# A change to a kernel

A Trainium2 kernel in Tile. Each change is traced through the code before it is run; then its result is given, and at the end why.

## The inputs

From the reference program:

~~~python
D_MODEL = 1024
BATCH = 1
SEQ = 2048
DEPTH = 2
DEC_BATCH = 1
DEC_SEQ = 32
PAST_LEN = 512
CHUNK = 64
HEAD_DIM = 64
ATTN_SCALE = HEAD_DIM ** -0.5
POOL_WINDOWS = (2, 4, 8, 16)
N_POOL_GROUPS = 4
C_POOL = D_MODEL // 2
POOL_GROUP = C_POOL // N_POOL_GROUPS
POOL_PAD = 15
SWA_HEADS = (D_MODEL // 2) // HEAD_DIM
SWA_KV_HEADS = 2
SWA_REP = SWA_HEADS // SWA_KV_HEADS
WINDOW = 128
SWA_NB = WINDOW // CHUNK
MIX_AB = C_POOL + SWA_HEADS * HEAD_DIM
AB_IN = MIX_AB + 2 * SWA_KV_HEADS * HEAD_DIM + MIX_AB
FOX_HEADS = D_MODEL // HEAD_DIM
MIX_C = FOX_HEADS * HEAD_DIM
C_IN = 4 * MIX_C + FOX_HEADS
QBLK = 128
FORGET_BIAS_INIT = 3.0
NORM_EPS = 1e-6
NEG_INF = -1e30
F32 = jnp.float32
kernel_name = 'chunk_causal_pool_swa_fox_hybrid_step'
_drawn_inputs = setup_inputs
def setup_inputs(seed: int = 0) -> dict:
    key = jax.random.key(seed)
    ks = jax.random.split(key, 24)
    nrm = lambda i, shape: jax.random.normal(ks[i], shape, F32)
    return {
        'x_prompt': nrm(0, (BATCH, SEQ, D_MODEL)),
        'x_sample': nrm(1, (DEC_BATCH, DEC_SEQ, D_MODEL)),
        'state_pool': nrm(2, (DEC_BATCH, POOL_PAD, C_POOL)),
        'cache_swa_k': nrm(3, (DEC_BATCH, WINDOW, SWA_KV_HEADS, HEAD_DIM)),
        'cache_swa_v': nrm(4, (DEC_BATCH, WINDOW, SWA_KV_HEADS, HEAD_DIM)),
        'cache_fox_k': nrm(5, (DEC_BATCH, PAST_LEN, FOX_HEADS, HEAD_DIM)),
        'cache_fox_v': nrm(6, (DEC_BATCH, PAST_LEN, FOX_HEADS, HEAD_DIM)),
        'cache_fox_logf': jax.nn.log_sigmoid(FORGET_BIAS_INIT + nrm(7, (DEC_BATCH, PAST_LEN, FOX_HEADS))),
        'norm0_g': 1.0 + 0.02 * nrm(8, (D_MODEL,)),
        'w_in0': nrm(9, (D_MODEL, AB_IN)) * D_MODEL ** -0.5,
        'w_pool': nrm(10, (N_POOL_GROUPS, POOL_GROUP, POOL_GROUP)) * POOL_GROUP ** -0.5,
        'pool_scale': 1.0 + 0.1 * nrm(11, (C_POOL,)),
        'swa_qn_g': 1.0 + 0.02 * nrm(12, (HEAD_DIM,)),
        'swa_kn_g': 1.0 + 0.02 * nrm(13, (HEAD_DIM,)),
        'swa_sinks': 0.5 * nrm(14, (SWA_HEADS,)),
        'w_out0': nrm(15, (MIX_AB, D_MODEL)) * MIX_AB ** -0.5,
        'norm1_g': 1.0 + 0.02 * nrm(16, (D_MODEL,)),
        'w_in1': nrm(17, (D_MODEL, C_IN)) * D_MODEL ** -0.5,
        'b_forget': FORGET_BIAS_INIT + 0.5 * nrm(18, (FOX_HEADS,)),
        'fox_qn_g': 1.0 + 0.02 * nrm(19, (HEAD_DIM,)),
        'fox_kn_g': 1.0 + 0.02 * nrm(20, (HEAD_DIM,)),
        'w_out1': nrm(21, (MIX_C, D_MODEL)) * MIX_C ** -0.5,
    }
def setup_inputs(seed=0):
    import zlib
    import numpy as np
    out = dict(_drawn_inputs(seed))
    spreads = {}
    factors = {'cache_fox_logf': 12.244,
     'norm0_g': 2.927,
     'swa_qn_g': 8.0,
     'swa_kn_g': 2.806,
     'swa_sinks': 64.0,
     'norm1_g': 2.798,
     'fox_qn_g': 8.0,
     'fox_kn_g': 2.944}
    for name, (base, spread) in spreads.items():
        noise = np.random.default_rng([zlib.crc32(name.encode()), seed]).standard_normal(out[name].shape)
        drawn = base * np.exp(spread * noise) if base else spread * noise
        out[name] = __import__('jax').numpy.asarray(drawn.astype(out[name].dtype))
    for name, factor in factors.items():
        out[name] = (out[name] * factor).astype(out[name].dtype)
    return out
~~~

## The kernel

This version passes the check below. Parts that the changes do not touch are left out, as marked.

~~~python
from contextlib import ExitStack, nullcontext
import concourse.bass as bass
import concourse.tile as tile
from concourse import mybir
from concourse.masks import make_identity
from concourse._compat import with_exitstack
F32 = mybir.dt.float32
F32R = mybir.dt.float32r
I32 = mybir.dt.int32
BF16 = mybir.dt.bfloat16
AF = mybir.ActivationFunctionType
ALU = mybir.AluOpType
AX = mybir.AxisListType
PSUM = bass.MemoryType.PSUM
P = 128
D = 1024
KT = D // P
NTOK = 2048
NS = 32
NALL = NTOK + NS
NT = NTOK // P
PIECES = ((0, 256), (256, 384), (640, 384), (1024, 384), (1408, 384), (1792, 288))
TCH = 384
NTC = len(PIECES)
HD = 64
PAST = 512
WIN = 128
EPS = 1e-6
BIG = 1e30
# ... lines 30 to 35 stand in the diff
def hybrid_step_kernel(ctx: ExitStack, tc: tile.TileContext, *args):
    nc = tc.nc
    (x_prompt, x_sample, state_pool, cache_swa_k, cache_swa_v, cache_fox_k, cache_fox_v, cache_fox_logf,
     norm0_g, w_in0, w_pool, pool_scale, swa_qn_g, swa_kn_g, swa_sinks, w_out0,
     norm1_g, w_in1, b_forget, fox_qn_g, fox_kn_g, w_out1,
     yp, ys, pool_p, pool_s, swk_p, swv_p, swk_s, swv_s, fk_p, fv_p, fl_p, fk_s, fv_s, fl_s) = args
    xp = x_prompt.rearrange("o t d -> (o t) d")
    xs = x_sample.rearrange("o t d -> (o t) d")
    ypo = yp.rearrange("o t d -> (o t) d")
    yso = ys.rearrange("o t d -> (o t) d")
    fkp = fk_p.rearrange("o t h d -> (o t) (h d)")
    fvp = fv_p.rearrange("o t h d -> (o t) (h d)")
    fks = fk_s.rearrange("o t h d -> (o t) (h d)")
    fvs = fv_s.rearrange("o t h d -> (o t) (h d)")
    def pool_of(**kw):
        return tc.tile_pool(reuse_waits="tile", **kw)
    def dram(shape, name):
        return tc.dram_tile(shape, F32, name=name)
    q0 = dram([NS, 512], "q0")
    k0 = dram([NS, 128], "k0")
    v0 = dram([NS, 128], "v0")
    qT0 = dram([8, 2, HD, NTOK], "qT0")
    kT0 = dram([2, 2, HD, NTOK], "kT0")
    vH0 = dram([NTOK, 2, 2 * HD], "vH0")
    m0T = dram([512, NALL], "m0T")
    sg0T = dram([512, NALL], "sg0T")
    x1 = dram([NALL, D], "x1")
    h1T = dram([D, NALL], "h1T")
# ... lines 64 to 75 stand in the diff
    def ctile(shape, name, dt=F32):
        return const.tile(shape, dt, name=name, tag=name)
    def load_bcast(vec, n, name):
        t = ctile([P, n], name)
        nc.gpsimd.dma_start(t, vec.unsqueeze(0).to_broadcast([P, n]))
        return t
    g0c = ctile([P, KT], "g0c")
    g1c = ctile([P, KT], "g1c")
    for t, g in ((g0c, norm0_g), (g1c, norm1_g)):
        nc.sync.dma_start(t, g.rearrange("(k p) -> p k", p=P))
    ident = ctile([P, P], "ident")
    make_identity(nc, ident)
# ... lines 88 to 99 stand in the diff
    gkf = load_bcast(fox_kn_g, HD, "gkf")
    for t in (gqs, gqf):
        nc.vector.tensor_scalar_mul(t, t, -(HD ** -0.5))
    nsink = load_bcast(swa_sinks, 8, "nsink")
    nc.vector.tensor_scalar_mul(nsink, nsink, -1.0)
    bfb = load_bcast(b_forget, 16, "bfb")
    psc = ctile([P, 4], "psc")
    nc.gpsimd.dma_start(psc, pool_scale.rearrange("(g c) -> c g", c=P))
    def rstd_of(ss, np_, n, count):
        v = small.tile([P, n], F32, name="rv", tag=f"rv{n}")[:np_]
        r = small.tile([P, n], F32, name="rr", tag=f"rr{n}")[:np_]
        t = small.tile([P, n], F32, name="rt", tag=f"rt{n}")[:np_]
        nc.vector.tensor_scalar(out=v, in0=ss, scalar1=1.0 / count, scalar2=EPS, op0=ALU.mult, op1=ALU.add)
        nc.scalar.activation(r, v, AF.Sqrt)
        nc.vector.reciprocal(r, r)
        nc.vector.tensor_tensor(out=t, in0=r, in1=r, op=ALU.mult)
        nc.vector.scalar_tensor_tensor(out=t, in0=t, scalar=-0.5, in1=v, op0=ALU.mult, op1=ALU.mult)
        nc.vector.scalar_tensor_tensor(out=r, in0=t, scalar=1.5, in1=r, op0=ALU.add, op1=ALU.mult)
# ... lines 118 to 126 left out
        for _ in range(3):
# ... lines 128 to 132 left out
    def split(hi, lo, src, eng_hi, eng_lo):
        if eng_hi is nc.scalar:
            nc.scalar.copy(hi, src)
        else:
            eng_hi.tensor_copy(hi, src)
        eng_lo.tensor_tensor(out=lo, in0=src, in1=f32(hi), op=ALU.subtract)
    pending = []
    def store(dst, src, eng=None):
        pending.append((dst, src, eng or nc.sync))
    def flush(n=0):
        while len(pending) > n:
            dst, src, eng = pending.pop(0)
            eng.dma_start(dst, src)
    class Proj:
# ... lines 147 to 186 left out
        def load(self, srcT):
            with pool_of(name="hload", bufs=3) as lp:
                for c0, n in [(c0, P) for c0 in range(0, NTOK, P)] + [(NTOK, NS)]:
                    st = lp.tile([P, KT, P], F32, name="hst", tag="hst")[:, :, :n]
                    nc.sync.dma_start(st, srcT[:, c0:c0 + n].rearrange("(k p) t -> p k t", p=P))
                    hi = self.at(0, c0, n)
                    lo = self.at(1, c0, n)
                    split(hi, lo, st, nc.scalar, nc.vector)
                    if c0 == NTOK:
                        nc.scalar.copy(self.hs[:, :, 0:NS], f32(hi))
                        nc.scalar.copy(self.hs[:, :, NS:2 * NS], f32(lo))
        def weights(self, cols, fast=False):
# ... lines 199 to 201 left out
            for k in range(KT):
                st = self.wp.tile([P, self.cw], F32, name="wst", tag="wst", bufs=3)[:, :width]
# ... lines 204 to 214 left out
        def prefetch(self, plan, fast=False):
            self.plan = [list(c) for c in plan]
            self.ahead = self.weights(self.plan.pop(0), fast)
        def next_weights(self):
            cur = self.ahead
# ... lines 220 to 250 left out
        def col_chunk(self, whi, wlo, c, tch):
# ... lines 252 to 255 left out
            for kt in range(KT):
                for a, b in ((whi, hi), (whi, lo), (wlo, hi)):
                    nc.tensor.matmul(ps, a[:, kt, c:c + P], b[:, kt, :], start=(i == 0), stop=(i == 3 * KT - 1))
# ... lines 259 to 264 left out
        def head_norm(self, src, np_, nh, gB, eng):
            sq = self.ev.tile([P, self.nh, HD], F32, name="sq", tag="sq", bufs=1)[:np_, :nh]
            nc.scalar.activation(sq, src, AF.Square)
            ss = small.tile([P, 8], F32, name="ssh", tag="ssh")[:np_, :nh]
            nc.vector.tensor_reduce(out=ss, in_=sq, axis=AX.X, op=ALU.add)
            r = rstd_of(ss, np_, nh, HD)
            o = self.ev.tile([P, self.nh, HD], F32, name="hno", tag="hno", bufs=self.hb)[:np_, :nh]
            nc.vector.tensor_tensor(out=o, in0=src, in1=r.unsqueeze(2).to_broadcast([np_, nh, HD]), op=ALU.mult)
            eng.tensor_tensor(out=o, in0=o, in1=gB[:np_].unsqueeze(1).to_broadcast([np_, nh, HD]), op=ALU.mult)
# ... lines 274 to 280 stand in the diff
                nc.tensor.transpose(pt[:, hp, t * P:(t + 1) * P], o[:, t, hp * P:(hp + 1) * P], ident)
        hl = ev.tile([P, 2, npair, 2 * P], F32R, name="qhl", tag="qhl", bufs=npair)
# ... lines 283 to 289 stand in the diff
        pj = Proj(es, w_in0, g0c, "a", CW, "left")
        pj.pt = es.enter_context(pool_of(name="apt", bufs=2, space=PSUM))
        pj.pm = es.enter_context(pool_of(name="apm", bufs=4, space=PSUM))
        ev_es = ExitStack()
        pj.ev = ev_es.enter_context(pool_of(name="ae", bufs=2))
        wpl_hi = pj.hp.tile([P, 4, P], F32R, name="wpl_hi", tag="wpl_hi")
        wpl_lo = pj.hp.tile([P, 4, P], F32R, name="wpl_lo", tag="wpl_lo")
        spT = pj.hp.tile([P, 4, PAD], F32, name="spT", tag="spT")
        invc = pj.hp.tile([P, PAD], F32, name="invc", tag="invc")
        pj.prefetch([[(1024, 256)]] + [[(512 + c * CW, CW)] for c in range(2)]
# ... lines 300 to 302 left out
        pj.nh = 4
        def turn0(o, t0, h0, npair, dstT, ev):
            pt = (pj.pm.tile([P, 512], F32, name="pm", tag="pm") if npair == 1 else
                  pj.pt.tile([P, KT, P], F32, name="hps", tag="hps").rearrange("p k t -> p (k t)")[:, 0:512])
            turn(pt, ev, o, t0, h0, npair, dstT)
        def ev_kv_full(ps, t0, per):
# ... lines 309 to 315 left out
            oo = o.rearrange("p (t h) d -> p t (h d)", t=2)
# ... lines 317 to 322 left out
        def ev_kv_s(so):
            o = pj.head_norm(so[:, 0:128].rearrange("p (h d) -> p h d", d=HD), NS, 2, gks, nc.gpsimd)
            oo = o.rearrange("p h d -> p (h d)")
# ... lines 326 to 332 left out
        with pool_of(name="plw", bufs=1) as plw:
# ... lines 334 to 346 left out
        pj.ev = ev_es.enter_context(pool_of(name="aq", bufs=2))
        pj.hb = 2
        pj.nh = 8
        for qc in range(2):
            c0 = qc * CW
            def ev_q(ps, t0, per, c0=c0):
                o = pj.head_norm(ps.rearrange("p t (h d) -> p (t h) d", d=HD), P, 8, gqs, nc.gpsimd)
                oo = o.rearrange("p (t h) d -> p t (h d)", t=per)
# ... lines 355 to 369 left out
        bias = smp.tile([P, 8, 2 * P], F32, name="bias", tag="bias")
        with pool_of(name="rel", bufs=1) as wk:
# ... lines 372 to 394 left out
        with pool_of(name="sprep", bufs=1) as wk:
# ... lines 396 to 415 left out
                    sg = pg.tile([P, TCH], F32, name="sg", tag="sg")[:, :n]
# ... lines 417 to 430 left out
                ext = pe.tile([P, PAD + TCH], F32, name="ext", tag="ext")
# ... lines 432 to 438 left out
                sg = pg.tile([P, TCH], F32, name="sg", tag="sg")[:, :nall]
# ... lines 440 to 471 left out
                        po = pe.tile([PAD, P], F32, name="po", tag="po", bufs=1)
# ... lines 473 to 489 left out
        for kt in range(KT):
            st = wl.tile([P, D], F32, name="xr", tag="xr")
# ... lines 492 to 494 left out
        for half in range(2):
            cs = slice(half * 512, (half + 1) * 512)
            ps = pp.tile([P, 512], F32, name="po", tag="po")
# ... lines 498 to 515 left out
    with ExitStack() as es:
# ... lines 517 to 519 left out
        wk = es.enter_context(pool_of(name="b2", bufs=2))
# ... lines 521 to 524 left out
        p_t = es.enter_context(pool_of(name="bpt", bufs=2, space=PSUM))
        p_s = es.enter_context(pool_of(name="bps", bufs=2, space=PSUM))
        p_a = es.enter_context(pool_of(name="bpa", bufs=2, space=PSUM))
        p_o = es.enter_context(pool_of(name="bpo", bufs=2, space=PSUM))
# ... lines 529 to 546 left out
                o.qs = ld.tile([P, 8, P], F32R, name="qs", tag="qs")
# ... lines 548 to 561 left out
            pr = wk.tile([P, 8, 256], F32, name="pr", tag="pr")[:nq, :, :nk]
            mn = small.tile([P, 8], F32, name="mn", tag="mn")[:nq]
            sm = small.tile([P, 8], F32, name="sm", tag="sm")[:nq]
            es_ = small.tile([P, 8], F32, name="es_", tag="es_")[:nq]
            for h2 in range(4):
                ps = p_s.tile([P, 2, 256], F32, name="ps", tag="ps")[:nq, :, :nk]
# ... lines 568 to 586 left out
            sg = wm.tile([P, 4, P], F32, name="sg", tag="sg")[:, :, :nq]
# ... lines 588 to 599 left out
            mix = wm.tile([P, 4, P], F32, name="mix", tag="mix")[:, :, :nq]
            for g in range(2):
                pa = p_a.tile([P, 4, P], F32, name="pa", tag="pa")[:, :, :nq]
                off = 0
                for bi, (nb, vv) in enumerate(o.blocks):
                    pt = p_t.tile([P, 4, P], F32, name="pt", tag="pt")[:nb, :, :nq]
                    for j in range(4):
                        nc.tensor.transpose(pt[:, j, :], o.pr[:, 4 * g + j, off:off + nb], ident[:nq, :nq])
                    ph = wm.tile([P, 4, P], F32R, name="ph", tag="ph")[:nb, :, :nq]
                    pl = wm.tile([P, 4, P], F32R, name="pl", tag="pl")[:nb, :, :nq]
# ... lines 610 to 621 left out
        wo = [bp.tile([P, 2, D], F32R, name=f"wo{kt}", tag=f"wo{kt}") for kt in range(KT)]
        def stage_out(o):
            o.xr = xr = wx.tile([P, D], F32, name="xr", tag="xr")[:o.nq]
            nc.sync.dma_start(xr, xp[o.r0:o.r0 + P, :] if o.t < NT else xs)
            out_proj(p_o, wl, o.lhs, wo, xr, x1[o.r0:o.r0 + o.nq, :], o.nq, nc.scalar if o.t == NT - 1 else nc.sync)
        def stage_norm(o):
# ... lines 628 to 634 left out
            for g in range(2):
                pt = p_t.tile([P, 4, P], F32, name="pt", tag="pt")[:, :, :n]
                for j in range(4):
                    kt = 4 * g + j
# ... lines 639 to 643 left out
        order = [NT] + list(range(NT))
        stages = (stage_load, stage_scores, stage_values, stage_out, stage_norm)
        def step(n):
# ... lines 647 to 659 left out
    mhs = late.tile([P, KT, 2 * NS], F32R, name="mhs", tag="mhs")
    with ExitStack() as es:
        pj = Proj(es, w_in1, g1c, "c", CW + 16, "right")
        p_t = es.enter_context(pool_of(name="ept", bufs=1, space=PSUM))
        p_a = es.enter_context(pool_of(name="epa", bufs=1, space=PSUM))
        pj.pm = es.enter_context(pool_of(name="cpm", bufs=4, space=PSUM))
        p_s = es.enter_context(pool_of(name="eps", bufs=1, space=PSUM))
# ... lines 667 to 670 left out
        pj.ev = ev_es.enter_context(pool_of(name="ce", bufs=2))
# ... lines 672 to 674 left out
        for qc in range(4):
# ... lines 676 to 695 left out
        with pool_of(name="lf", bufs=1) as lf:
            upper = lf.tile([P, P], F32, name="upper", tag="upper")
            nc.vector.memset(upper, 1.0)
            nc.gpsimd.affine_select(out=upper, in_=upper, pattern=[[1, P]], compare_op=ALU.is_ge, fill=0.0,
                                    base=0, channel_multiplier=-1)
# ... lines 701 to 721 left out
            def running_sums(src_h, nt, dst, tag):
                n = 16 * nt
                flat = src_h.rearrange("p h t -> p (h t)")
                pcs = p_s.tile([P, 2, 512], F32, name="pss", tag="pss")
                pc, ptot = (pcs[:, i, :n].rearrange("p (h t) -> p h t", h=16) for i in range(2))
                nc.tensor.matmul(pc.rearrange("p h t -> p (h t)"), upper, flat, start=True, stop=True)
                nc.tensor.matmul(ptot.rearrange("p h t -> p (h t)"), ones, flat, start=True, stop=True)
                off = lf.tile([P, 16, nt], F32, name="off", tag="off")
                nc.vector.memset(off[:, :, 0:1], 0.0)
                for t in range(1, nt):
                    nc.vector.tensor_tensor(out=off[:, :, t:t + 1], in0=ptot[:, :, t - 1:t], in1=off[:, :, t - 1:t],
                                            op=ALU.add)
                nc.vector.tensor_tensor(out=off, in0=pc, in1=off, op=ALU.add)
                fo = off.rearrange("p h t -> p (h t)")
                for j in range(0, n, P):
                    m = min(P, n - j)
                    ptr = p_t.tile([P, 512], F32, name="pt", tag="pt")[:m, :P]
# ... lines 739 to 748 stand in the diff
            nc.vector.memset(lsh, 0.0)
# ... lines 750 to 762 stand in the diff
                    if out_p is not None:
                        store(rows(out_p[:, c0:c0 + CW], t0, per), oo)
                    pj.turns(lambda f=turn1: f(oo, t0))
                def ev_q_s(so):
                    o = pj.head_norm(so.rearrange("p (h d) -> p h d", d=HD), NS, 4, gB, nc.gpsimd)
                    oo = o.rearrange("p h d -> p (h d)")
                    nc.sync.dma_start(dst[:, c0:c0 + CW], oo)
                    if out_s is not None:
                        nc.sync.dma_start(out_s[:, c0:c0 + CW], oo)
                pj.token_major([(base + c0, CW)], ev_q, ev_q_s)
# ... lines 773 to 777 left out
        pe = es.enter_context(pool_of(name="cpe", bufs=2, side="right"))
        NK = PAST + NS
        wk = es.enter_context(pool_of(name="e2", bufs=1))
        oT = wk.tile([P, 8, NS], F32, name="oT", tag="oT")
        eye2 = wk.tile([NS, 2 * NS], BF16, name="eye2", tag="eye2")
        for hh in range(2):
# ... lines 784 to 787 left out
        def sample_pair(hp):
# ... lines 789 to 793 left out
            cb = wk.tile([2 * NS, NK], F32, name="cbs", tag="cbs")
# ... lines 795 to 823 left out
            mn = small.tile([2 * NS, 1], F32, name="mns", tag="mns")
            rs = small.tile([2 * NS, 1], F32, name="rss", tag="rss")
            pr = wk.tile([2 * NS, 5 * P], F32, name="prs", tag="prs")
# ... lines 827 to 835 left out
            pt = p_t.tile([P, 512], F32, name="pt", tag="pt")[:, :10 * NS].rearrange("p (b q) -> p b q", b=5)
            for b in range(5):
                nc.tensor.transpose(pt[:, b, :], pr[:, b * P:(b + 1) * P], ident[:2 * NS, :2 * NS])
            ph = wk.tile([P, 5, 2 * NS], F32R, name="phs", tag="phs")
            pl = wk.tile([P, 5, 2 * NS], F32R, name="pls", tag="pls")
            split(ph, pl, pt, nc.scalar, nc.vector)
            yield
            pa = p_a.tile([2 * NS, P], F32, name="pas", tag="pas")
# ... lines 844 to 846 left out
            op = wk.tile([2 * NS, P], F32, name="ops", tag="ops")
            nc.vector.tensor_scalar_mul(op, pa, rs[:, 0:1])
            yield
            pt = p_t.tile([P, 512], F32, name="pt", tag="pt")
# ... lines 851 to 857 left out
        for gc in range(4):
            if gc:
                whi, wlo = pj.next_weights()
            for tch in range(NTC):
                for cc in range(2):
                    r0 = gc * CW + cc * P
                    ps = first if unit == 0 else pj.col_chunk(whi, wlo, cc * P, tch)
                    c0, n = PIECES[tch]
                    sg = pe.tile([P, TCH], F32, name="sg", tag="sg", bufs=3)[:, :n]
                    nc.scalar.activation(sg, ps, AF.Tanh, scale=0.5)
                    nc.vector.scalar_tensor_tensor(out=sg, in0=sg, scalar=1.0, in1=ps, op0=ALU.add, op1=ALU.mult)
                    flush()
                    store(sg1T[r0:r0 + P, c0:c0 + n], sg, nc.scalar if gc == 3 else nc.sync)
                    if tch == NTC - 1:
                        t = pe.tile([P, NS], F32, name="sgs", tag="sgs", bufs=8)
                        nc.vector.tensor_copy(t, sg[:, n - NS:])
                        sgs.append(t)
                    if unit % 4 == 0 and unit < 32:
                        flight.append(sample_pair(unit // 4))
                    flight = [g for g in flight if next(g, 0) is None]
                    unit += 1
        flush()
        while flight:
            flight = [g for g in flight if next(g, 0) is None]
        for hp in range(8):
# ... lines 883 to 1080 stand in the diff
_OUTS = [((1, 2048, 1024), 'float32'), ((1, 32, 1024), 'float32'), ((1, 15, 512), 'float32'),
         ((1, 15, 512), 'float32'), ((1, 128, 2, 64), 'float32'), ((1, 128, 2, 64), 'float32'),
         ((1, 128, 2, 64), 'float32'), ((1, 128, 2, 64), 'float32'), ((1, 2048, 16, 64), 'float32'),
         ((1, 2048, 16, 64), 'float32'), ((1, 2048, 16), 'float32'), ((1, 32, 16, 64), 'float32'),
         ((1, 32, 16, 64), 'float32'), ((1, 32, 16), 'float32')]
def kernel(**inputs):
# ... lines 1087 to 1089 left out
    from concourse import mybir as _mybir
    from concourse.bass_utils import run_bass_kernel_spmd as _run
    nc = _bacc.Bacc("TRN2", target_bir_lowering=False, num_devices=1)
    arrays, args = {}, []
    for name in _INS:
        a = _np.ascontiguousarray(inputs[name])
        arrays[f"in_{name}_dram"] = a
        args.append(nc.dram_tensor(f"in_{name}_dram", a.shape, _mybir.dt.from_np(a.dtype), kind="ExternalInput").ap())
    for i, (shape, dtype) in enumerate(_OUTS):
        dt = _mybir.dt.from_np(_np.dtype(dtype))
        args.append(nc.dram_tensor(f"out_{i}_dram", shape, dt, kind="ExternalOutput").ap())
# ... lines 1101 to 1104 left out
~~~

## The check

Each version is built for the chip and then run in the instruction-level simulator with its race detector on. The run must end, and the outputs must be finite and agree with the reference within bounds. A version can fail by a data race, a semaphore race, a deadlock, NaN or inf, wrong values, a read of memory that it has not written, or a refusal by the build. The simulator fills memory that was never written with NaN and refuses most reads of bytes that still belong to an earlier tile. Tile gives a tile its slot at its first write; tiles of one tag take their slots in the order in which the code first writes them, while other ready work may be reordered; a deadlock over slots is found when the kernel is built.

## Change 1, to the kernel above

~~~diff
--- before.py
+++ after.py
@@ -30,6 +30,8 @@
 WINDOWS = (2, 4, 8, 16)
 PAD = 15
 CW = 256
+XR = 2 * HD + 4
+KC = HD + 4
 def f32(ap):
     return ap.bitcast(F32)
 @with_exitstack
@@ -64,12 +66,11 @@
     q1 = dram([NS, D], "q1")
     k1 = dram([NS, D], "k1")
     v1 = dram([NS, D], "v1")
-    qT = dram([16, 2, HD, NTOK], "qT")
-    kT = dram([16, 2, HD, NTOK], "kT")
+    qX = dram([16, XR, NTOK], "qX")
+    kX = dram([16, XR, NTOK], "kX")
     vH = dram([NTOK, 16, 2 * HD], "vH")
     sg1T = dram([D, NALL], "sg1T")
     m1T = dram([D, NALL], "m1T")
-    cT = dram([256, P], "cT")
     cS = dram([80, P], "cS")
     const = ctx.enter_context(pool_of(name="const", bufs=1))
     small = ctx.enter_context(pool_of(name="small", bufs=4))
@@ -88,12 +89,17 @@
     identb = ctile([P, P], "identb", BF16)
     nc.vector.tensor_copy(identb, ident)
     maskb = ctile([P, P], "maskb", BF16)
+    maskTb = ctile([P, P], "maskTb", BF16)
     with pool_of(name="setup", bufs=1) as setup:
         mask = setup.tile([P, P], F32, name="mask", tag="mask")
         nc.vector.memset(mask, 0.0)
         nc.gpsimd.affine_select(out=mask, in_=mask, pattern=[[-1, P]], compare_op=ALU.is_ge, fill=BIG,
                                 base=0, channel_multiplier=1)
         nc.vector.tensor_copy(maskb, mask)
+        nc.vector.memset(mask, 0.0)
+        nc.gpsimd.affine_select(out=mask, in_=mask, pattern=[[1, P]], compare_op=ALU.is_ge, fill=BIG,
+                                base=0, channel_multiplier=-1)
+        nc.vector.tensor_copy(maskTb, mask)
     gqs = load_bcast(swa_qn_g, HD, "gqs")
     gks = load_bcast(swa_kn_g, HD, "gks")
     gqf = load_bcast(fox_qn_g, HD, "gqf")
@@ -274,7 +280,7 @@
             return o
     def rows(ap, t0, per):
         return ap[t0 * P:(t0 + per) * P, :].rearrange("(t p) c -> p t c", p=P)
-    def turn(pt, ev, o, t0, h0, npair, dstT):
+    def turn(pt, ev, o, t0, h0, npair, dstT, order=(0, 1)):
         pt = pt[:, :npair * 2 * P].rearrange("p (h t) -> p h t", h=npair)
         for hp in range(npair):
             for t in range(2):
@@ -283,7 +289,7 @@
         split(hl[:, 0], hl[:, 1], pt, nc.scalar, nc.vector)
         for hh in range(2):
             for w in range(2):
-                store(dstT[h0 + hh:h0 + 2 * npair:2, w, :, t0 * P:(t0 + 2) * P].rearrange("h d t -> d h t"),
+                store(dstT[h0 + hh:h0 + 2 * npair:2, order[w], :, t0 * P:(t0 + 2) * P].rearrange("h d t -> d h t"),
                       f32(hl[hh * HD:(hh + 1) * HD, w]))
     smp_es = ExitStack()
     with ExitStack() as es:
@@ -739,10 +745,23 @@
                     nc.tensor.transpose(ptr, fo[:, j:j + m], ident)
                     o = lf.tile([P, P], F32, name="lfo", tag="lfo", bufs=2)[:m]
                     nc.vector.tensor_copy(o, ptr)
-                    nc.sync.dma_start(dst[j:j + m, :], o)
+                    if dst is not None:
+                        nc.sync.dma_start(dst[j:j + m, :], o)
+                        continue
+                    ch, cl = (lf.tile([P, P], F32R, name=n, tag=n, bufs=2) for n in ("lfh", "lfl"))
+                    split(ch, cl, o, nc.vector, nc.vector)
+                    for i, t in enumerate((ch, cl)):
+                        for h in range(j // nt, (j + m) // nt):
+                            nc.sync.dma_start(kX[h, 2 * HD + 2 + i, :].rearrange("(t k) -> t k", k=P),
+                                              f32(t[h * nt - j:(h + 1) * nt - j, :]))
             lph = lf.tile([P, 16, NT], F32, name="lph", tag="lph")
             nc.vector.tensor_copy(lph, lp.rearrange("p t h -> p h t"))
-            running_sums(lph, NT, cT, "p")
+            running_sums(lph, NT, None, "p")
+            for t, r0, v in ((qX, 0, 0.0), (qX, 2, 1.0), (kX, 0, -1.0)):
+                e = lf.tile([32, 512], F32, name="ext", tag="ext")
+                nc.vector.memset(e, v)
+                for j in range(0, NTOK, 512):
+                    nc.sync.dma_start(t[:, 2 * HD + r0:2 * HD + r0 + 2, j:j + 512], e)
             lc = lf.tile([P, 4, 16], F32, name="lc", tag="lc")
             nc.sync.dma_start(lc, cache_fox_logf.rearrange("o (t p) h -> p (o t) h", p=P))
             lsh = lf.tile([P, 16, 5], F32, name="lsh", tag="lsh")
@@ -750,13 +769,13 @@
             nc.vector.tensor_copy(lsh[:, :, 0:4], lc.rearrange("p t h -> p h t"))
             nc.vector.tensor_copy(lsh[:NS, :, 4:5], ls.unsqueeze(2))
             running_sums(lsh, 5, cS, "s")
-        cTh = cT.rearrange("(h t) k -> h (t k)", h=16)
+        qP, kP = (t[:, 0:2 * HD, :].rearrange("h (w d) t -> h w d t", w=2) for t in (qX, kX))
         cSh = cS.rearrange("(h t) k -> h (t k)", h=16)
-        for base, gB, dst, dstT, out_p, out_s in ((0, gqf, q1, qT, None, None), (1024, gkf, k1, kT, fkp, fks)):
+        for base, gB, dst, dstT, out_p, out_s in ((0, gqf, q1, qP, None, None), (1024, gkf, k1, kP, fkp, fks)):
             for qc in range(4):
                 c0 = qc * CW
                 def turn1(oo, t0, c0=c0, dstT=dstT):
-                    turn(p_t.tile([P, 512], F32, name="pt", tag="pt"), pj.ev, oo, t0, c0 // HD, 2, dstT)
+                    turn(p_t.tile([P, 512], F32, name="pt", tag="pt"), pj.ev, oo, t0, c0 // HD, 2, dstT, (1, 0))
                 def ev_q(ps, t0, per):
                     o = pj.head_norm(ps.rearrange("p t (h d) -> p (t h) d", d=HD), P, 8, gB, nc.gpsimd)
                     oo = o.rearrange("p (t h) d -> p t (h d)", t=per)
@@ -883,198 +902,270 @@
             nc.vector.tensor_tensor(out=sgs[hp], in0=oT[:, hp, :], in1=sgs[hp], op=ALU.mult)
             split(mhs[:, hp, 0:NS], mhs[:, hp, NS:2 * NS], sgs[hp], nc.vector, nc.vector)
     with ExitStack() as es:
-        st = es.enter_context(pool_of(name="d1", bufs=1))
-        ws = es.enter_context(pool_of(name="d2", bufs=2))
-        wk = es.enter_context(pool_of(name="d3", bufs=2))
-        p_t = es.enter_context(pool_of(name="dpt", bufs=3, space=PSUM))
+        wk = es.enter_context(pool_of(name="d1", bufs=2))
+        p_s = es.enter_context(pool_of(name="dps", bufs=2, space=PSUM))
+        p_t = es.enter_context(pool_of(name="dpt", bufs=2, space=PSUM))
         p_a = es.enter_context(pool_of(name="dpa", bufs=1, space=PSUM))
-        p_s = es.enter_context(pool_of(name="dps", bufs=2, space=PSUM))
-        HALF = NTOK // 2
-        def load_head(h, half):
-            qs, ka, kb, vhl, cb = [wk.tile([P, HALF], F32 if n == "cb" else F32R, name=n, tag=f"{n}{half}",
-                                           bufs=2 - half) for n in ("qs", "ka", "kb", "vhl", "cb")]
-            ts = slice(half * HALF, (half + 1) * HALF)
-            vhl = vhl.rearrange("p (t c) -> p t c", c=P)
-            nc.gpsimd.dma_start(qs, qT[h, :, :, ts].rearrange("w d t -> (w d) t"))
-            nc.gpsimd.dma_start(ka, kT[h, :, :, ts].rearrange("w d t -> (w d) t"))
-            for w in range(2):
-                nc.gpsimd.dma_start(kb[w * HD:(w + 1) * HD, :], kT[h, 1 - w, :, ts])
-            nc.sync.dma_start(cb, cTh[h:h + 1, ts].to_broadcast([P, HALF]))
-            nc.gpsimd.dma_start(vhl, vH[ts, h, :].rearrange("(t p) c -> p t c", p=P))
-            tiles[h, half] = qs, ka, kb, vhl, cb
-        SCH = HALF
-        AVL = 4
-        PM, PS, PFB, PHB = 5, (0, 2), 3, 7
-        def scores(h, qb, sm, prs):
-            q0_ = qb * P % HALF
-            lhs = tiles[h, qb * P // HALF][0][:, q0_:q0_ + P]
-            L = (qb + 1) * P
-            pr = st.tile([P, NTOK], F32, name="pr", tag="pr", bufs=8)
-            prs.append(pr)
-            mns = []
-            for c0 in range(0, L, SCH):
-                n = min(SCH, L - c0)
-                _, ka, kb, _, cb = tiles[h, c0 // HALF]
-                ps = p_s.tile([P, SCH], F32, name="ps", tag="ps")
-                for s0 in range(0, n, 512):
-                    m = min(512, n - s0)
-                    diag = c0 + s0 + m == L
-                    ks = slice(s0, s0 + m)
-                    nc.tensor.matmul(ps[:, s0:s0 + m], lhs, ka[:, ks], start=True, stop=False)
-                    nc.tensor.matmul(ps[:, s0:s0 + m], lhs, kb[:, ks], start=False, stop=not diag)
-                    if diag:
-                        nc.tensor.matmul(ps[:, s0 + m - P:s0 + m], identb, maskb, start=False, stop=True)
-                mn = small.tile([P, 1], F32, name="mnf", tag="mnf", bufs=16)
-                nc.vector.tensor_tensor_reduce(out=pr[:, c0:c0 + n], in0=ps[:, :n], in1=cb[:, :n], scale=1.0,
-                                               scalar=mns[-1][:, 0:1] if mns else 3e38, op0=ALU.add, op1=ALU.min,
-                                               accum_out=mn)
-                mns.append(mn)
-                if c0 + n == L:
-                    nc.scalar.activation(pr[:, :L], pr[:, :L], AF.Exp, bias=mns[-1][:, 0:1], scale=-1.0, accum_out=sm)
-                yield
-        def values(h, I, prs, dst, a, o):
-            vhl = [tiles[h, b // 8][3][:, b % 8] for b in range(4 * I + 4)]
-            pa = p_a.tile([P, 512], F32, name="pa", tag="pa")
-            nkb = 4 * I + 4
-            queue = []
-            def av(b, r0, ph, pl):
-                for i, pp in enumerate((ph, pl)):
-                    nc.tensor.matmul(pa[:, r0 * P:], vhl[b], pp[:, r0:].rearrange("p r q -> p (r q)"),
-                                     start=(b == 0 and i == 0), stop=(b == nkb - 1 and i == 1))
-            for b in range(nkb):
-                r0 = max(0, b - 4 * I)
-                pt = p_t.tile([P, 4, P], F32, name="pt", tag="pt")
-                for r in range(r0, 4):
-                    nc.tensor.transpose(pt[:, r, :], prs[r][:, b * P:(b + 1) * P], ident)
-                ph = wk.tile([P, 4, P], F32R, name="ph", tag="ph", bufs=PHB)
-                pl = wk.tile([P, 4, P], F32R, name="pl", tag="pl", bufs=PHB)
-                if h < 15 and b % PM in PS:
-                    pf = wk.tile([P, 4, P], F32, name="pf", tag="pf", bufs=PFB)
-                    nc.scalar.copy(pf[:, r0:], pt[:, r0:])
-                    split(ph[:, r0:], pl[:, r0:], pf[:, r0:], nc.vector, nc.gpsimd)
-                else:
-                    split(ph[:, r0:], pl[:, r0:], pt[:, r0:], nc.scalar, nc.vector)
-                queue.append((b, r0, ph, pl))
-                if len(queue) > AVL:
-                    av(*queue.pop(0))
-                yield
-            while queue:
-                av(*queue.pop(0))
-            tmp = ws.tile([P, 512], F32, name="tmp", tag="tmp")
-            nc.scalar.copy(tmp[a], pa[o])
-            nc.vector.tensor_tensor(out=dst[a], in0=pa[a], in1=tmp[a], op=ALU.add)
+        p_o = es.enter_context(pool_of(name="dpo", bufs=1, space=PSUM))
+        G = 512
+        NG = NTOK // G
+        SCH = 1024
+        AVL = 3
+        AHEAD = 2
+        def fixed(shape, name, dt=F32):
+            return wk.tile(shape, dt, name=name, tag=name, bufs=1)
+        twos = fixed([P, 2, P], "twos", F32R)
+        f = wk.tile([P, 2, P], F32, name="mix", tag="mix", bufs=1)
+        nc.vector.memset(f, 0.0)
+        for hh in range(2):
+            nc.vector.memset(f[:, hh, hh * HD:(hh + 1) * HD], 2.0)
+        nc.vector.tensor_copy(twos, f)
+        zero = wk.tile([P, 4, HD], F32, name="mix", tag="mix", bufs=1)
+        nc.vector.memset(zero, 0.0)
+        turned = [fixed([P, 4, HD + 2], f"tm{i}", F32R) for i in range(2)]
+        for t in turned:
+            nc.vector.tensor_copy(t[:, :, 0:HD], zero)
+        units = [(I, h) for I in range(NG) for h in range(16)]
+        data = {}
+        BUFS = {"qc": 4, "kc": 9, "qd": 3, "kd": 6, "vhl": 6}
+        room = dict(BUFS)
+        def tile_of(tag):
+            room[tag] -= 1
+            return wk.tile([P, G], F32R, name=tag, tag=tag, bufs=BUFS[tag])
+        def load(n, tag, c):
+            I, h = units[n]
+            cs = slice(c * G, (c + 1) * G)
+            t = tile_of(tag)
+            data.setdefault(n, {}).setdefault(tag, []).append(t)
+            if tag in ("qc", "kc"):
+                nc.sync.dma_start(f32(t[:KC]), (qX if tag == "qc" else kX)[h, HD:XR, cs])
+            elif tag == "qd":
+                for w in range(2):
+                    nc.sync.dma_start(f32(t[w * HD:(w + 1) * HD]), qX[h, (1 - w) * HD:(2 - w) * HD, cs])
+            elif tag == "kd":
+                nc.sync.dma_start(f32(t), kX[h, 0:P, cs])
+            else:
+                nc.sync.dma_start(f32(t).rearrange("p (t c) -> p t c", c=P),
+                                  vH[cs, h, :].rearrange("(t p) c -> p t c", p=P))
+        loads = [[(n, *x) for n, (I, _) in enumerate(units) for x in [("qc", I)] + [("kc", c) for c in range(I + 1)]],
+                 [(n, *x) for n, (I, _) in enumerate(units)
+                  for x in [("qd", I)] + [(t, c) for c in range(I + 1) for t in ("kd", "vhl")]]]
+        def prefetch():
+            for queue in loads:
+                while queue and room[queue[0][1]]:
+                    load(*queue.pop(0))
+        def minima(n):
+            I, h = units[n]
+            d = data[n]
+            mn = small.tile([P, 4, 2], F32, name="mn", tag="mn", bufs=4)
+            parts = 1
+            for r in range(4):
+                L = (4 * I + r + 1) * P
+                for c0 in range(0, L, SCH):
+                    m = min(SCH, L - c0)
+                    ps = p_s.tile([P, SCH], F32, name="ps", tag="ps")
+                    for s0 in range(0, m, G):
+                        w = min(G, m - s0)
+                        diag = c0 + s0 + w == L
+                        nc.tensor.matmul(ps[:, s0:s0 + w], d["qc"][0][:KC, r * P:(r + 1) * P],
+                                         d["kc"][(c0 + s0) // G][:KC, :w], start=True, stop=not diag)
+                        if diag:
+                            nc.tensor.matmul(ps[:, s0 + w - P:s0 + w], identb, maskb, start=False, stop=True)
+                    i = c0 // SCH
+                    parts = max(parts, i + 1)
+                    nc.vector.tensor_reduce(out=mn[:, r, i:i + 1], in_=ps[:, :m], axis=AX.X, op=ALU.min)
+                    yield
+            tm = turned[n % 2]
+            if parts > 1:
+                m1 = small.tile([P, 4], F32, name="mn1", tag="mn1", bufs=4)
+                nc.vector.tensor_tensor(out=m1.unsqueeze(2), in0=mn[:, :, 0:1], in1=mn[:, :, 1:2], op=ALU.min)
+                m1 = m1.unsqueeze(2)
+            else:
+                m1 = mn[:, :, 0:1]
+            split(tm[:, :, HD:HD + 1], tm[:, :, HD + 1:HD + 2], m1, nc.vector, nc.vector)
             yield
-        def finish(hp, I, op, rs):
-            cs = slice(I * 512, (I + 1) * 512)
-            pt = p_t.tile([P, 4, P], F32, name="pt", tag="pt")
-            rx = ws.tile([P, 4, 2, HD], F32, name="rx", tag="rx", bufs=1)
-            rr = small.tile([P, 2, 4], F32, name="rr4", tag="rr4")
-            nc.vector.reciprocal(rr, rs[:, :, 4 * I:4 * I + 4])
-            nc.vector.tensor_scalar_mul(rx, rr.rearrange("p h t -> p t h").unsqueeze(3).to_broadcast([P, 4, 2, HD]), 0.5)
+            pt = p_t.tile([P, G], F32, name="pt", tag="pt")
             for r in range(4):
-                nc.tensor.transpose(pt[:, r, :], rx[:, r].rearrange("p h d -> p (h d)"), ident)
-            sg = ws.tile([P, 512], F32, name="sg", tag="sg")
+                nc.tensor.transpose(pt[:HD + 2, r * P:(r + 1) * P], f32(tm[:, r, :]), ident)
+            nc.scalar.copy(d["qc"][0][HD:HD + 2, :], pt[HD:HD + 2, :])
+            yield
+        accs, ops = {}, {}
+        waiting = []
+        def used(*tags):
+            for t in tags:
+                room[t] += 1
+        def weigh(n, b):
+            I, h = units[n]
+            d = data[n]
+            r0 = max(0, b - 4 * I)
+            cs, ks, c = slice(r0 * P, G), slice(b % 4 * P, (b % 4 + 1) * P), b // 4
+            pt = p_t.tile([P, G], F32, name="pt", tag="pt")
+            diag = b >= 4 * I
+            nc.tensor.matmul(pt[:, cs], d["kd"][c][:, ks], d["qd"][0][:, cs], start=True, stop=False)
+            nc.tensor.matmul(pt[:, cs], d["kc"][c][:KC, ks], d["qc"][0][:KC, cs], start=False, stop=not diag)
+            if diag:
+                nc.tensor.matmul(pt[:, r0 * P:(r0 + 1) * P], identb, maskTb, start=False, stop=True)
+            if b == 0:
+                pf = accs[n] = wk.tile([P, G], F32, name="acc", tag="acc", bufs=3)
+            else:
+                pf = wk.tile([P, G], F32, name="pf", tag="pf", bufs=3)
+            nc.scalar.activation(pf[:, cs], pt[:, cs], AF.Exp, scale=-1.0)
+            ph = wk.tile([P, G], F32R, name="ph", tag="ph", bufs=6)
+            pl = wk.tile([P, G], F32R, name="pl", tag="pl", bufs=6)
+            split(ph[:, cs], pl[:, cs], pf[:, cs], nc.scalar, nc.vector)
+            if b:
+                nc.gpsimd.tensor_tensor(out=accs[n][:, cs], in0=accs[n][:, cs], in1=pf[:, cs], op=ALU.add)
+            waiting.append((n, b, cs, ph, pl))
+            if b % 4 == 3:
+                used("kc", "kd")
+                if b == 4 * I + 3:
+                    used("qc", "qd")
+            while len(waiting) > AVL:
+                values()
+        pas = {}
+        def values():
+            n, b, cs, ph, pl = waiting.pop(0)
+            I, h = units[n]
+            last = b == 4 * I + 3
+            if b == 0:
+                pas[n] = p_a.tile([P, G], F32, name="pa", tag="pa")
+            v = data[n]["vhl"][b // 4][:, b % 4 * P:(b % 4 + 1) * P]
+            for i, pp in enumerate((ph, pl)):
+                nc.tensor.matmul(pas[n][:, cs], v, pp[:, cs], start=(b == 0 and i == 0), stop=(last and i == 1))
+            if b % 4 == 3:
+                used("vhl")
+            if not last:
+                return
+            hp, hh = divmod(h, 2)
+            if hh == 0:
+                ops[I, hp] = wk.tile([P, G], F32, name="op", tag="op", bufs=2)
+            a, o = (slice(hh * HD, (hh + 1) * HD), slice((1 - hh) * HD, (2 - hh) * HD))
+            tmp = wk.tile([P, G], F32, name="tmp", tag="tmp", bufs=1)
+            nc.scalar.copy(tmp[a], pas[n][o])
+            nc.vector.tensor_tensor(out=ops[I, hp][a], in0=pas[n][a], in1=tmp[a], op=ALU.add)
+            del pas[n], data[n]
+            if hh == 1:
+                finish(n)
+        def finish(n):
+            I, h = units[n]
+            hp = h // 2
+            cs = slice(I * G, (I + 1) * G)
+            sg = wk.tile([P, G], F32, name="sg", tag="sg", bufs=2)
             nc.sync.dma_start(sg, sg1T[hp * P:(hp + 1) * P, cs])
-            nc.vector.tensor_tensor(out=sg, in0=pt.rearrange("p r q -> p (r q)"), in1=sg, op=ALU.mult)
-            nc.gpsimd.tensor_tensor(out=sg, in0=sg, in1=op, op=ALU.mult)
+            den = p_t.tile([P, G], F32, name="pt", tag="pt")
+            for hh in range(2):
+                acc = accs.pop(n - 1 + hh)
+                ah = wk.tile([P, G], F32R, name="ph", tag="ph", bufs=6)
+                al = wk.tile([P, G], F32R, name="pl", tag="pl", bufs=6)
+                split(ah, al, acc, nc.scalar, nc.gpsimd)
+                for i, x in enumerate((ah, al)):
+                    nc.tensor.matmul(den, twos[:, hh, :], x, start=(hh == 0 and i == 0), stop=(hh == 1 and i == 1))
+            rec = wk.tile([P, G], F32, name="rec", tag="rec", bufs=1)
+            nc.vector.reciprocal(rec, den)
+            nc.gpsimd.tensor_tensor(out=sg, in0=sg, in1=rec, op=ALU.mult)
+            nc.gpsimd.tensor_tensor(out=sg, in0=sg, in1=ops.pop((I, hp)), op=ALU.mult)
             nc.sync.dma_start(m1T[hp * P:(hp + 1) * P, cs], sg)
-        def chain(gens):
-            for g in gens:
-                yield from g
-        def weave(main, n_main, side, n_side):
-            done = 0
-            for i, _ in enumerate(main):
-                want = n_side if i + 1 >= n_main else (i + 1) * n_side // n_main
-                while done < want:
-                    if next(side, 0) == 0:
-                        break
-                    done += 1
-            for _ in side:
-                pass
-        def n_chunks(I):
-            return sum(-(-(4 * I + r + 1) * P // SCH) for r in range(4))
-        tiles = {}
-        load_head(0, 0)
-        rsd, opd, prd = {}, {}, {}
-        def score_group(h, I):
-            hp = h // 2
-            if hp not in rsd:
-                rsd[hp] = small.tile([P, 2, NT], F32, name="rs", tag="rs", bufs=3)
-            prs = prd[h, I] = []
-            return chain([scores(h, 4 * I + r, rsd[hp][:, h % 2, 4 * I + r:4 * I + r + 1], prs)
-                          for r in range(4)])
-        def marked(g):
-            for _ in g:
-                yield 1
         wo = []
         def load_wo():
-            kt = len(wo)
-            if kt < 6:
-                w = [wk.tile([P, D], F32R, name="wo", tag=n + "001"[kt // 2], bufs=2 - kt // 4)
-                     for n in (("qs", "ka"), ("kb", "cb"))[kt % 2]]
-            else:
-                w = st.tile([P, 2, D], F32R, name="pr", tag="pr", bufs=8)
-                w = [w[:, 0], w[:, 1]]
-            f = st.tile([P, NTOK], F32, name="pr", tag="pr", bufs=8)[:, :D]
-            nc.sync.dma_start(f, w_out1[kt * P:(kt + 1) * P, :])
-            split(w[0], w[1], f, *((nc.gpsimd, nc.gpsimd) if kt in (0, 1, 2, 4) else (nc.scalar, nc.vector)))
-            wo.append(w)
-        seq = [(h, I) for h in range(16) for I in range(4)]
-        for _ in score_group(0, 0):
-            pass
-        for n, (h, I) in enumerate(seq):
-            hp, hh = divmod(h, 2)
-            if I == 0:
-                load_head(h, 1)
-            if I == 1 and h + 1 < 16:
-                load_head(h + 1, 0)
-            nxt = seq[n + 1] if n + 1 < len(seq) else None
-            side = marked(score_group(*nxt)) if nxt else iter(())
-            if hh == 0:
-                opd[hp, I] = ws.tile([P, 512], F32, name="op", tag="op", bufs=6)
-            a, o = (slice(0, 64), slice(64, 128)) if hh == 0 else (slice(64, 128), slice(0, 64))
-            weave(values(h, I, prd.pop((h, I)), opd[hp, I], a, o), 4 * I + 5, side,
-                  n_chunks(nxt[1]) if nxt else 0)
-            if hh == 1:
-                finish(hp, I, opd.pop((hp, I)), rsd[hp])
-            if h == 15 and I < 3:
-                for _ in range((1, 1, 2)[I]):
-                    load_wo()
-        while len(wo) < KT:
-            load_wo()
-        def out1(lhs, res, dst, n):
+            for kt in range(KT):
+                w = fixed([P, 2, D], f"wo{kt}", F32R)
+                f = wk.tile([P, D], F32, name="mix", tag="mix", bufs=1)
+                nc.sync.dma_start(f, w_out1[kt * P:(kt + 1) * P, :])
+                split(w[:, 0], w[:, 1], f, nc.scalar, nc.vector)
+                wo.append(w)
+                yield
+        def halves(t):
+            mix = wk.tile([P, KT, P], F32, name="mix", tag="mix", bufs=1)
+            nc.sync.dma_start(mix, m1T[:, t * P:(t + 1) * P].rearrange("(k p) t -> p k t", p=P))
+            m2 = wk.tile([P, 2, KT, P], F32R, name="m2", tag="m2", bufs=2)
+            split(m2[:, 0], m2[:, 1], mix, nc.scalar, nc.vector)
+            return m2[:, 0], m2[:, 1]
+        def out1(lhs, res, dst, n, psum):
             for half in range(2):
                 cs = slice(half * 512, (half + 1) * 512)
-                ps = p_s.tile([P, SCH], F32, name="ps", tag="ps")[:, :512]
+                xr = wk.tile([P, 512], F32, name="xr", tag="xr", bufs=2)[:n]
+                nc.sync.dma_start(xr, res[:, cs])
+                ps = psum()
                 i = 0
                 for kt in range(KT):
-                    ops = [(lhs[0], 0), (lhs[0], 1), (lhs[1], 0)] if n == P else [(lhs, 0), (lhs, 1)]
-                    for a, j in ops:
-                        nc.tensor.matmul(ps[:a.shape[2]], a[:, kt, :], wo[kt][j][:, cs], start=(i == 0),
-                                         stop=(i == len(ops) * KT - 1))
+                    mms = [(lhs[0], 0), (lhs[0], 1), (lhs[1], 0)] if n == P else [(lhs, 0), (lhs, 1)]
+                    for a, j in mms:
+                        nc.tensor.matmul(ps[:a.shape[2]], a[:, kt, :], wo[kt][:, j, cs], start=(i == 0),
+                                         stop=(i == len(mms) * KT - 1))
                         i += 1
-                xr = ws.tile([P, 512], F32, name="op", tag="op", bufs=6)[:n]
-                nc.sync.dma_start(xr, res[:, cs])
+                    if kt % 2:
+                        yield
                 if n < P:
-                    t = ws.tile([P, 512], F32, name="op", tag="op", bufs=6)[:n]
+                    t = wk.tile([P, 512], F32, name="xr", tag="xr", bufs=2)[:n]
                     nc.scalar.copy(t, ps[NS:2 * NS])
-                    nc.gpsimd.tensor_tensor(out=xr, in0=xr, in1=t, op=ALU.add)
+                    nc.vector.tensor_tensor(out=xr, in0=xr, in1=t, op=ALU.add)
                 nc.vector.tensor_tensor(out=xr, in0=ps[:n], in1=xr, op=ALU.add)
                 nc.sync.dma_start(dst[:, cs], xr)
-        out1(mhs, x1[NTOK:NALL, :], yso, NS)
-        def halves(t):
-            if t % 2 == 0:
-                mix = st.tile([P, KT, 2 * P], F32, name="pr", tag="pr", bufs=8)
-                nc.sync.dma_start(mix, m1T[:, t * P:(t + 2) * P].rearrange("(k p) t -> p k t", p=P))
-                mixes[t], mixes[t + 1] = mix[:, :, 0:P], mix[:, :, P:2 * P]
-            m2 = st.tile([P, 2, KT, P], F32R, name="pr", tag="pr", bufs=8)
-            split(m2[:, 0], m2[:, 1], mixes[t], nc.scalar, nc.vector)
-            return m2[:, 0], m2[:, 1]
-        mixes = {}
-        nxt = halves(0)
-        for t in range(NT):
-            cur, nxt = nxt, halves(t + 1) if t + 1 < NT else None
-            out1(cur, x1[t * P:(t + 1) * P, :], ypo[t * P:(t + 1) * P, :], P)
+        def one_bank():
+            return p_o.tile([P, 512], F32, name="po", tag="po")
+        def two_banks():
+            return p_s.tile([P, SCH], F32, name="ps", tag="ps")[:, :512]
+        def group_out(I, psum):
+            nxt = halves(4 * I)
+            for _ in range(8):
+                yield
+            for t in range(4 * I, 4 * I + 4):
+                cur, nxt = nxt, halves(t + 1) if t + 1 < 4 * I + 4 else None
+                yield from out1(cur, x1[t * P:(t + 1) * P, :], ypo[t * P:(t + 1) * P, :], P, psum)
+        def beside(I):
+            if I == 0:
+                yield from load_wo()
+                return
+            if I == 1:
+                yield from out1(mhs, x1[NTOK:NALL, :], yso, NS, one_bank)
+            yield from group_out(I - 1, one_bank)
+        BESIDE = [8, 48, 40, 40]
+        LATE = 6
+        prefetch()
+        ready = 0
+        for n in range(AHEAD):
+            for _ in minima(n):
+                pass
+            ready += 1
+        step = 0
+        side = beside(0)
+        done = 0
+        for n, (I, h) in enumerate(units):
+            if h == 0:
+                for _ in side:
+                    pass
+                side, done, step = beside(I), 0, 0
+            nkb = 4 * (I + 1)
+            todo = []
+            while ready < min(len(units), n + (AHEAD if I == 0 else 1) + 1):
+                todo.append(minima(ready))
+                ready += 1
+            parts = 0
+            total = sum(4 * (1 if 4 * units[ready - 1][0] + 4 <= 8 else 2) + 2 for _ in todo)
+            for b in range(nkb):
+                weigh(n, b)
+                prefetch()
+                want = total if b == nkb - 1 else min(total - 1, -(-(b + 1) * 4 * total // (3 * nkb)))
+                while todo and parts < want:
+                    if next(todo[0], 0) == 0:
+                        todo.pop(0)
+                        continue
+                    parts += 1
+                step += 1
+                if step > LATE:
+                    want2 = -(-(step - LATE) * BESIDE[I] // (16 * nkb - LATE))
+                    while done < want2:
+                        next(side, 0)
+                        done += 1
+            for g in todo:
+                for _ in g:
+                    pass
+        while waiting:
+            values()
+        for _ in side:
+            pass
+        for _ in group_out(NG - 1, two_banks):
+            pass
 _INS = ['x_prompt', 'x_sample', 'state_pool', 'cache_swa_k', 'cache_swa_v', 'cache_fox_k', 'cache_fox_v',
         'cache_fox_logf', 'norm0_g', 'w_in0', 'w_pool', 'pool_scale', 'swa_qn_g', 'swa_kn_g', 'swa_sinks', 'w_out0',
         'norm1_g', 'w_in1', 'b_forget', 'fox_qn_g', 'fox_kn_g', 'w_out1']
~~~

### Trace

1. Hunks in order.
- XR=132 and KC=68 are added.
- DRAM `qT`, `kT`, `cT` give way to `qX`, `kX` [16,132,2048].
- `maskTb` (bf16, const) is added.
- `turn` gains `order`.
- `running_sums` with `dst=None` writes kX rows 130 and 131 through new lf tags `lfh`, `lfl`. Tag `ext` fills constant rows.
- `turn1` passes (1, 0).
- The last phase is rewritten: pool d1, PSUM pools dps/dpt/dpa/dpo, transposed scores, and output projection woven in.

2. Who writes qX and kX? With order (1, 0), hi (w=0) goes to rows 64..127 and lo to 0..63. The loop `((qX, 0, 0.0), (qX, 2, 1.0), (kX, 0, -1.0))` fills qX 128,129 with 0, qX 130,131 with 1, and kX 128,129 with -1, over j=0,512,1024,1536. For kX 130,131: nt=16, j=0 gives h=0..7 at rows 0..127, and j=128 gives h=8..15 at rows `h*16-128`=0..127. All 132 rows of both are written before the last phase. The constant DMA has destination [16,2,512] and source [32,512]: element counts agree (16384) and the order is h then row. Whether the builder demands equal shapes is not printed, so it remains a small risk.

3. Do the scores add up? `qc` takes rows 64..131: q_hi, two zero rows, ones. `kc` takes k_hi, -1, -1, c_hi, c_lo. The first product is q_hi·k_hi + c. `qd` has partitions 0..63 from qX 64..127 (hi) and 64..127 from rows 0..63 (lo); `kd` is lo then hi, so the product is k_lo·q_hi + k_hi·q_lo. Together these are the three split products. The minimum is split into hi and lo at columns 64,65 of `tm`, transposed to `pt[:66]`, and copied to `qc[64:66]`; times -1, twice, it subtracts m. Then `Exp, scale=-1.0` gives exp(m - s). m misses the small cross terms, but numerator and denominator use the same m, and the miss is far below overflow.

4. Mask: the transposed block is [key, query]. `pattern=[[1, P]], channel_multiplier=-1` keeps 0 where query - key >= 0 and fills BIG otherwise, so keys after the query give exp(-1e30)=0. The diagonal matmul lands at block r0=b-4I, the first block of `cs`. The second memset of `mask` overwrites a tile that the `maskb` copy reads; Tile tracks that WAR.

5. Are unwritten bytes read? `mn` has two columns. I=0,1: L ≤ 1024, parts=1, only column 0 is used. I=2: L=1152..1536; I=3: L=1664..2048; two pieces for every r, so both columns exist. For b=0, r0=0 on every I, so `acc` is written whole and later adds take `cs` only. `pa` starts at b=0 over 512 columns. `tm[:, :, 0:HD]` is zeroed. Rows 68..127 of `qc`/`kc` are never written, but every use has `[:KC]`.

6. Normalisation: `twos[:, hh]` holds 2.0 in columns hh*64..+63, so den is twice the key sum on that head's partitions. `sg1T` holds (1+tanh)·x, twice the silu; 1/den supplies 0.5. For hh=0, v_hi sits on partitions 0..63 and v_lo is moved through `tmp`; hh=1 mirrors it.

7. Could `data[n]` lack a chunk when used? I=0: the first prefetch fills qc for n=0..3; minima(4) runs at n=2, after n=0 returned its qc. I=1: n=16 holds qc 16..19 and 8 kc. I=3: n and n+1 hold 4+4 kc of 9 slots; after `weigh(n-1, 15)` all kc of n-1 are returned and n+1's complete, before minima(n+1). vhl: three values lag, so one chunk of n-1 remains, and five of six slots serve n. Room rises only after the last read is issued, so no load waits on a later reader.

8. Slots of the other tags. `acc`: n's last value pops at `weigh(n+1, 2)`, so n-1, n, n+1 coexist: 3 of 3. `ph`/`pl`: three waiting plus the new one, or finish's one, of 6. `pa`: unit n+1's first value follows n's last. `po` is one bank held across yields, and the next half asks after the add. `xr`: at most xr and t, two slots. `m2`: cur and next, two. `mix` is never held across a yield. `pt` is consumed without a yield. No cycle appears.

9. Does `group_out(I-1)` read m1T too early? The last `finish` of group I-1 is issued at step 3 of the next group; the side starts at step 7. The final group follows the drain of `waiting`. Yields: load_wo 8, group 8+32=40, sample 8 more, matching BESIDE.

10. PSUM: 2×2 + 2 + 1 + 1 = 8 banks. SBUF of d1: twos 1024, mix 4096, tm 2112, loads 28×2048=57344, acc/pf/ph/pl 18×2048=36864, op/tmp/sg/rec 12288, wo 65536, m2 16384, xr 4096; total 199744 bytes. The Trainium skill's SBUF page gives about 208 KiB usable, so about 13,000 remain. Printed const is about 2.5 KiB, small about 3 KiB, mhs 2 KiB, leaving more than 5 KiB. lf grows by 4 KiB in a phase whose total cannot be formed.

11. Legality: the last phase's GpSimd operands (`acc`, `pf`, `sg`, `rec`, `al`, `ah`, `op`) are all SBUF, which the skill's PSUM rule needs. The loads moved from GpSimd to sync bitcast the destination, `f32(t)`, so no cast arises on HWDGE; the skill's DMA page ties casts to SWDGE. The q, k and c bytes were rounded to F32R before being stored. `vH`'s writer is left out. Whether the builder wants a rounding writer for F32R operands is not printed.

12. Weighing: no order, slot or value fault follows from the printed lines. The riskiest access is the rewrite of `qc[64:66]` between the minima and `weigh`; the tracked WAR and RAW on that tile, and `weigh(n)` following minima(n), close it. What remains is builder refusal: the constant DMA's shapes, F32R producers, space in lf. A pass is forecast.

Verdict before the run: it passes the check (chance of passing: 69 in 100).

### Result

The version deadlocked.

~~~text
DeadlockException: Deadlock detected!
Tile mix_20132 (needed by I-20133, InstDMACopy from kernel.py::1073) is waiting for a slot of tag 'mix' (without tag= or offset=, a tile's tag is its name) of pool 'd1' (bufs=1); all of that tag's slots are held by mix_19943.
Tile wo0_19942 (needed by I-19945, InstTensorCopy from kernel.py::141) is waiting for a slot of tag 'wo0' (without tag= or offset=, a tile's tag is its name) of pool 'd1' (bufs=1); all of that tag's slots are held by wo0_19759.
Tile xr_22922 (needed by I-22923, InstDMACopy from kernel.py::1087) is waiting for a slot of tag 'xr' (without tag= or offset=, a tile's tag is its name) of pool 'd1' (bufs=2); all of that tag's slots are held by xr_22412, xr_22661.
If the tiles on a line above must be live at the same time, raise bufs= for their tag or give some of them another tag.
  line 1192, in kernel: with _tile.TileContext(nc, schedule_with_timeline_sim=True) as tc:
~~~

## Trying a fix

The message says that `wo0_19942` waits for the single slot of tag `wo0`, held by `wo0_19759`. Only `load_wo` makes that tag, so it ran twice. The change sets `side = beside(0)` before the loop. At n=0, `h == 0` drains that generator, which fills `wo[0]` to `wo[7]`, and then makes `beside(0)` again. Its second `load_wo` needs the slot, but `out1` still reads the first tiles through `wo[kt]` up to the last group. The second load's split therefore never runs: `mix_19943` stays held, `mix_20132` in `halves` waits, and `xr_22922` behind the stalled `out1`. A repair has to run `load_wo` once. Starting with an empty iterator does so and keeps the weaving; raising bufs would need another 65536 bytes for unused copies, more than remain.

~~~diff
--- before.py
+++ after.py
@@ -1129,5 +1129,5 @@
             ready += 1
         step = 0
-        side = beside(0)
+        side = iter(())
         done = 0
         for n, (I, h) in enumerate(units):
~~~

Draining the empty iterator at n=0 does nothing, and the one `beside(0)` made there gives eight loads after `LATE`, before group 1 reads `wo`. Each `wo` tag is then written once and each `mix` tile of `load_wo` and `halves` is released by its split. No tile or byte is added. The deadlock may have hidden a race, a wrong value or a builder refusal. The slot counts of the other tags hold on recount, so a pass is likely. Chance of passing: 80 in 100.

The patched version passed the check.

The pass confirms that a second `load_wo` was the deadlock. It was not run on a chip. The patch cures the fault for the check and gives up no overlap; `if h == 0 and I:` would also do. Two statements need correcting. "`mix_20132` in `halves`": counted from the hunk header, line 1073 is the `w_out1` load in `load_wo`. The `mix` tiles of `halves` queue behind it, so the `out1` that needs them stalls while its `wo` tiles stay held. "Only `load_wo` makes that tag": `bp.tile` does too, in another pool.

## Why change 1 failed

The rule that decides, from the check and the code: tiles of one tag are first written in code order, so with `bufs=1` a replacement cannot be written before the old tile's last reader, and that reader must not need anything queued behind the replacement. Before the change `load_wo` took `kt = len(wo)` and its last calls stood under `while len(wo) < KT`, so no weight was loaded twice.

On a chip. The build stops while the instructions are being ordered, so no program exists and nothing reaches a chip.

The trace in hindsight. Step 9 counted "load_wo 8" against BESIDE but did not run the loop's first trip. `if h == 0:` already holds at n=0, beside a `side` made just above the loop.

Step 8 listed `acc`, `ph`, `po`, `xr`, `m2` and `mix`, but no `wo` tag, and concluded "No cycle appears". Step 12 repeated that error: "no order, slot or value fault follows from the printed lines" does not hold, since `if h == 0:` and `fixed` are both printed. "`mix` is never held across a yield" took issue order for release: the slot frees only when `split` has run. Following `fixed([P, 2, D], f"wo{kt}", F32R)` through two calls of `load_wo` shows sixteen tiles for eight single slots, with `wo` holding sixteen entries and the first eight read to the end.

The space sum of step 10 recounts to 199744 bytes and stands. The risks in steps 2, 10 and 11 (constant DMA shapes, `lf` space, F32R producers) were not faults: the patched version leaves those lines unchanged and passes.

To carry over. When a change weaves a generator that allocates tiles into a loop, run the first trip by hand and count how often the generator is created and drained. A repeated run deadlocks when it asks for more slots than `bufs` gives and the readers of the earlier tiles need something queued behind the new ones.
